# A change to a kernel

A Trainium2 kernel in raw Bass. Each change is traced through the code before it is run; then its result is given, and at the end why.

## The inputs

From the reference program:

~~~python
D_MODEL = 1024
BATCH = 1
SEQ = 1024
DEPTH = 1
NORM_EPS = 1e-6
RWKV_HEAD = 64
RWKV_HEADS = 8
RWKV_DIM = RWKV_HEADS * RWKV_HEAD
DECAY_LORA = 64
ICLR_LORA = 64
GATE_LORA = 160
GN_EPS = 64e-5
MLA_HEADS = 8
Q_LORA = 256
KV_LORA = 128
NOPE_DIM = 64
ROPE_DIM = 32
V_DIM = 64
ROPE_THETA = 10000.0
Q_BLOCK = 128
D_FF = 4 * D_MODEL
RWKV_SIZES = (RWKV_DIM, RWKV_DIM, RWKV_DIM, DECAY_LORA, ICLR_LORA, GATE_LORA)
RWKV_COLS = 3 * RWKV_DIM + DECAY_LORA + ICLR_LORA + GATE_LORA
IN_SIZES = (RWKV_COLS, Q_LORA, KV_LORA, ROPE_DIM, D_MODEL, D_MODEL)
IN_COLS = RWKV_COLS + Q_LORA + KV_LORA + ROPE_DIM + 2 * D_MODEL
kernel_name = 'hybrid_rwkv7_mla_gated_block'
_drawn_inputs = setup_inputs
def setup_inputs(seed: int = 0) -> dict:
    key = jax.random.key(seed)
    ks = jax.random.split(key, 32)
    f32 = jnp.float32
    L = DEPTH
    def nrm(k, shape, scale):
        return jax.random.normal(k, shape, f32) * scale
    def gain(k, shape):
        return 1.0 + 0.05 * jax.random.normal(k, shape, f32)
    return {
        'x': jax.random.normal(ks[0], (BATCH, SEQ, D_MODEL), f32),
        'positions': jnp.broadcast_to(jnp.arange(SEQ, dtype=jnp.int32)[None, :], (BATCH, SEQ)),
        'norm_mix': gain(ks[1], (L, D_MODEL)),
        'w_in': nrm(ks[2], (L, D_MODEL, IN_COLS), D_MODEL ** -0.5),
        'mu_shift': jax.random.uniform(ks[3], (L, RWKV_COLS), f32, 0.0, 1.0),
        'w0': jax.random.uniform(ks[4], (L, RWKV_DIM), f32, -6.0, 1.0),
        'w_up': nrm(ks[5], (L, DECAY_LORA, RWKV_DIM), 0.5 * DECAY_LORA ** -0.5),
        'a0': nrm(ks[6], (L, RWKV_DIM), 0.5),
        'a_up': nrm(ks[7], (L, ICLR_LORA, RWKV_DIM), 0.5 * ICLR_LORA ** -0.5),
        'g_up': nrm(ks[8], (L, GATE_LORA, RWKV_DIM), GATE_LORA ** -0.5),
        'k_k': 0.85 + 0.05 * jax.random.normal(ks[9], (L, RWKV_DIM), f32),
        'k_a': gain(ks[10], (L, RWKV_DIM)),
        'r_k': nrm(ks[11], (L, RWKV_HEADS, RWKV_HEAD), 0.1),
        'ln_w': gain(ks[12], (L, RWKV_DIM)),
        'ln_b': nrm(ks[13], (L, RWKV_DIM), 0.02),
        'w_o_rwkv': nrm(ks[14], (L, RWKV_DIM, D_MODEL), RWKV_DIM ** -0.5),
        'q_norm': gain(ks[15], (L, Q_LORA)),
        'w_uq': nrm(ks[16], (L, Q_LORA, MLA_HEADS * (NOPE_DIM + ROPE_DIM)), Q_LORA ** -0.5),
        'kv_norm': gain(ks[17], (L, KV_LORA)),
        'w_ukv': nrm(ks[18], (L, KV_LORA, MLA_HEADS * (NOPE_DIM + V_DIM)), KV_LORA ** -0.5),
        'w_o_mla': nrm(ks[19], (L, MLA_HEADS * V_DIM, D_MODEL), (MLA_HEADS * V_DIM) ** -0.5),
        'w_out': nrm(ks[20], (L, D_MODEL, D_MODEL), D_MODEL ** -0.5),
        'norm_ffn': gain(ks[21], (L, D_MODEL)),
        'w_ff_up': nrm(ks[22], (L, D_MODEL, D_FF), D_MODEL ** -0.5),
        'w_ff_down': nrm(ks[23], (L, D_FF, D_MODEL), D_FF ** -0.5),
        'norm_final': gain(ks[24], (D_MODEL,)),
    }
def setup_inputs(seed=0):
    import zlib
    import numpy as np
    out = dict(_drawn_inputs(seed))
    spreads = {}
    factors = {'w_up': 7.22,
     'k_k': 29.616,
     'k_a': 3.076,
     'ln_w': 17.054,
     'ln_b': 40.959,
     'q_norm': 8.0,
     'kv_norm': 8.0,
     'norm_ffn': 3.563,
     'r_k': 3.512}
    for name, (base, spread) in spreads.items():
        noise = np.random.default_rng([zlib.crc32(name.encode()), seed]).standard_normal(out[name].shape)
        drawn = base * np.exp(spread * noise) if base else spread * noise
        out[name] = jnp.asarray(drawn.astype(out[name].dtype))
    for name, factor in factors.items():
        out[name] = (out[name] * factor).astype(out[name].dtype)
    return out
~~~

## The kernel

This version passes the check below. Parts that the changes do not touch are left out, as marked.

~~~python
import numpy as np
import concourse.bass as bass
from concourse import mybir
from contextlib import ExitStack
F32, F32R, I32 = mybir.dt.float32, mybir.dt.float32r, mybir.dt.int32
ALU = mybir.AluOpType
ACT = mybir.ActivationFunctionType
AXX = mybir.AxisListType.X
P = 128
T, D, FF = 1024, 1024, 4096
NT, KD, NF = T // P, D // P, FF // P
HALF = 512
# ... lines 13 to 26 left out
NG = FF // (2 * P)
# ... lines 28 to 108 left out
UP_AT = {wp: n for n, wp in enumerate(UP_ORDER)}
# ... lines 110 to 112 left out
for _n, _wp in enumerate(UP_ORDER):
# ... lines 114 to 119 left out
ADDED = {cg: n + 1 for n, cg in enumerate(add_order())}
# ... lines 121 to 137 left out
def program(nc, a, out):
# ... lines 139 to 151 left out
    with ctx:
# ... lines 153 to 265 left out
        x_hi = (hT[1][:, 4:6, t0], hT[0][:, 4:6, t1])
        x_lo = (hT[1][:, 6:8, t0], hT[0][:, 6:8, t1])
        y_hi = (yh0[:], hT[1][:, 4:6, t1])
        y_lo = (yl0[:], hT[1][:, 6:8, t1])
        ylast = place(11, ("ylast_hi", [P, NG, HALF], F32R), ("ylast_lo", [P, NG, HALF], F32R))
        xlast = [x[:, 0:4, t1] for x in hT]
        wsm, = place(119, ("wsm", [P, HALF], F32))
        z_raw = [place(at, (f"z_raw{n}", [P, 2, HALF], F32))[0] for n, at in enumerate((107, 111, 119, 123))]
# ... lines 274 to 287 left out
        ps = [ctx.enter_context(nc.psum_tensor(f"bank{i}", [P, 512], F32)) for i in range(8)]
# ... lines 289 to 328 left out
        s_pe0 = sem("pT_first_evacuated")
        s_pe1 = sem("pT_second_evacuated")
        s_pv = sem("pv_done")
# ... lines 332 to 443 left out
        s_dh, s_dl = Again(s_pe0, 64), Again(s_pv, 32)
# ... lines 445 to 473 left out
        with nc.Block() as block:
            @block.sync
            def _(sp):
# ... lines 477 to 495 left out
                def store_chunk(w):
# ... lines 497 to 504 left out
                    elif n == NRC - 1:
                        sp.wait_ge(s_zl, 2)
                        for q in range(TAIL_STORES):
                            for m, src in enumerate((zhigh[q * TW:(q + 1) * TW, w % 2, 1:TQ + 1], zlow[q * TW:(q + 1) * TW, 0:TQ])):
# ... lines 509 to 620 left out
                for r, m in enumerate((0, 0, 1)):
# ... lines 622 to 676 left out
                def load_step(s):
# ... lines 678 to 680 left out
                    if s >= 2:
                        sp.wait_ge(*s_dl(down_splits(s - 3) + 2))
# ... lines 683 to 690 left out
                    if src_a is not None:
                        if two_sums and s % NS >= 4:
                            sp.wait_ge(*s_dl(down_splits(s - 2)))
# ... lines 694 to 744 left out
            def _(pool):
# ... lines 746 to 765 left out
                for w, sign in enumerate((-1.0, 1.0)):
# ... lines 767 to 795 left out
                for r in (0, CH):
                    for w, kind in enumerate((1, 0, 1)):
# ... lines 798 to 875 left out
            def _(act):
# ... lines 877 to 976 left out
                for n, (kind, g, j) in enumerate(OUTS):
# ... lines 978 to 1148 left out
                def tat_evac(i):
                    act.wait_ge(s_tam, i + 1)
                    for m, src in enumerate((ps[4][:, 0:256], ps[6][:, 256:512])):
# ... lines 1152 to 1353 left out
                def round_step(s):
# ... lines 1355 to 1363 left out
                    if q == len(DOWN) - 1:
                        nc.scalar.activation(x_hi[b][:, :, 0:3 * P], x_raw[b][:, :, 0:3 * P], ACT.Copy).then_inc(s_dh.sem, 1)
                        nc.scalar.activation(xlast[0][:, g // 4, (g % 4) * P:(g % 4 + 2) * P].rearrange("p (g t) -> p g t", t=P),
                                             x_raw[b][:, :, 3 * P:HALF], ACT.Copy).then_inc(s_dh.sem, 1)
                        return
                    nc.scalar.activation(x_hi[b], x_raw[b], ACT.Copy).then_inc(s_dh.sem, 1)
                    if DOWN[q][3] is not None:
                        act.wait_ge(*s_ys(down_sums(s)))
                    nc.scalar.activation(y_hi[b], yb_raw[b], ACT.Copy).then_inc(s_dh.sem, 1)
                def round_last(s):
                    g = 2 * (s % NS)
                    act.wait_ge(*s_ys(down_sums(s)))
                    nc.scalar.activation(ylast[0][:, g:g + 2, :], z_raw[s % 4][:], ACT.Copy).then_inc(s_dh.sem, 1)
# ... lines 1377 to 1451 left out
            def _(dve):
# ... lines 1453 to 1571 left out
                for n, (kind, g, j) in enumerate(OUTS):
# ... lines 1573 to 2070 left out
                def rest_step(s):
# ... lines 2072 to 2078 left out
                    dve.wait_ge(*s_dh(n + 1))
                    if q == len(DOWN) - 1:
                        g = 2 * (s % NS)
                        nc.vector.tensor_tensor(x_lo[b][:, :, 0:3 * P], x_raw[b][:, :, 0:3 * P], x_hi[b][:, :, 0:3 * P].bitcast(F32),
                                                ALU.subtract).then_inc(s_dl.sem, 1)
                        dve.wait_ge(*s_dh(n + 2))
                        hi, lo = [x[:, g // 4, (g % 4) * P:(g % 4 + 2) * P].rearrange("p (g t) -> p g t", t=P) for x in xlast]
                        nc.vector.tensor_tensor(lo, x_raw[b][:, :, 3 * P:HALF], hi.bitcast(F32), ALU.subtract).then_inc(s_dl.sem, 1)
                    else:
                        nc.vector.tensor_tensor(x_lo[b], x_raw[b], x_hi[b].bitcast(F32), ALU.subtract).then_inc(s_dl.sem, 1)
                        dve.wait_ge(*s_dh(n + 2))
                        nc.vector.tensor_tensor(y_lo[b], yb_raw[b], y_hi[b].bitcast(F32), ALU.subtract).then_inc(s_dl.sem, 1)
                def sum_last(s):
                    b = s % 2
                    dve.wait_ge(*s_dl(down_splits(s - 1) + 2))
                    dve.wait_ge(*s_ld[b](16 * down_loads(s)))
                    nc.vector.tensor_tensor(z_raw[s % 4][:], yb_raw[b], z_raw[s % 4][:], ALU.add).then_inc(s_ys.sem, 1)
                def rest_last(s):
                    g = 2 * (s % NS)
                    dve.wait_ge(*s_dh(down_splits(s + 2)))
                    nc.vector.tensor_tensor(ylast[1][:, g:g + 2, :], z_raw[s % 4][:], ylast[0][:, g:g + 2, :].bitcast(F32),
                                            ALU.subtract).then_inc(s_dl.sem, 1)
# ... lines 2101 to 2219 left out
            def _(pe):
# ... lines 2221 to 2235 left out
                def project_c(i, k0=0, k1=KD):
# ... lines 2237 to 2239 left out
                    for k in range(k0, k1):
# ... lines 2241 to 2243 left out
                        for m, (st, mv) in enumerate(((uT[0], wc_hi), (uT[1], wc_hi), (uT[0], wc_lo))):
                            ins = nc.tensor.matmul(ps[4 + i % 2][:, 0:CC], st[:, k, tok], mv[:, k, :],
# ... lines 2246 to 2268 left out
                def first_gate(g):
                    pe.wait_ge(s_wcl, KD + 1)
                    for k in range(KD):
                        for m, (st, mv) in enumerate(((ew_hi, uT[0]), (ew_lo, uT[0]), (ew_hi, uT[1]))):
                            ins = nc.tensor.matmul(ps[6 + g][:], st[:, k, :], mv[:, k, g * HALF:(g + 1) * HALF],
# ... lines 2274 to 2282 left out
                def project(n):
# ... lines 2284 to 2293 left out
                    if kind == "v":
                        tok = slice(j * P, (j + 1) * P)
                        terms = [(st[:, 2, tok], mv[:, 1, :]) for st, mv in ((cT[0], ukv_hi), (cT[1], ukv_hi), (cT[0], ukv_lo))]
                    elif kind == "k":
                        pe.wait_ge(s_ul, 3)
                        terms = [(st[:, 0, j * P:(j + 1) * P], mv[:, 2, g * HALF:(g + 1) * HALF])
                                 for st, mv in ((ukv_hi, cT[0]), (ukv_lo, cT[0]), (ukv_hi, cT[1]))]
                    else:
                        pe.wait_ge(s_ul, 2)
                        col = {"x": 2 * j * P, "rot": (2 * j + 1) * P, "q": (4 + j) * P}[kind]
                        terms = [(st[:, k, col:col + P], mv[:, k, g * HALF:(g + 1) * HALF]) for k in range(2)
                                 for st, mv in ((uq_hi, cT[0]), (uq_lo, cT[0]), (uq_hi, cT[1]))]
                    for m, (st, mv) in enumerate(terms):
                        ins = nc.tensor.matmul(bank[:], st, mv, start=(m == 0), stop=(m == len(terms) - 1))
# ... lines 2308 to 2374 left out
                def fill(bank, g, j0, j1):
                    for j in range(j0, j1):
                        k = j // 3
                        st, mv = ((fw_hi, uT[0]), (fw_lo, uT[0]), (fw_hi, uT[1]))[j % 3]
                        ins = nc.tensor.matmul(ps[bank][:], st[:, k, :], mv[:, k, g * HALF:(g + 1) * HALF],
# ... lines 2380 to 2425 left out
                def half_chunk(w, g):
# ... lines 2427 to 2437 left out
                    for k in range(KD):
                        for m, (st, mv) in enumerate(((w_hi, uT[0]), (w_lo, uT[0]), (w_hi, uT[1]))):
                            ins = nc.tensor.matmul(ps[2 * slot + g][:], st[:, slot, k, :], mv[:, k, g * HALF:(g + 1) * HALF],
# ... lines 2441 to 2519 left out
                tiles = ((0, 0), (1, 1), (0, 1), (1, 0))
                def naturals(i, c):
# ... lines 2522 to 2526 left out
                    for w, src in enumerate((ar[:, c, 0, tok], bT[:, c, tok], zk[:, c, tok], vT[:, i, c, :])):
                        ins = nc.tensor.transpose(ps[0][:, w * P:(w + 1) * P], src, ident[:])
                    ins.then_inc(s_tn, 1)
                def products(i, hs):
# ... lines 2531 to 2533 left out
                    for q in range(2):
                        c = 2 * hs + q
                        for h, m in tiles:
# ... lines 2537 to 2539 left out
                        for h, m in tiles:
# ... lines 2541 to 2568 left out
                def solve_a(i):
# ... lines 2570 to 2573 left out
                    for c in range(RC):
                        for m, h in tiles:
# ... lines 2576 to 2709 left out
                def branch(b, g, w, first=None):
                    src, sl = (yin, oin)[w], slice(g * HALF, (g + 1) * HALF)
                    for k in range(RC):
                        if first is not None:
                            pe.wait_ge(s_ctl, 6 + RC * first + k + 1)
                        for m, (st, mv_) in enumerate(((wo_hi, src[0]), (wo_lo, src[0]), (wo_hi, src[1]))):
                            ins = nc.tensor.matmul(ps[4 * b + 2 * g + w][:], st[:, b, w, k, :], mv_[:, k, sl],
# ... lines 2717 to 2755 left out
                def out_slice(n, k, parts=(0, 1, 2)):
                    i, sl = n // 2, slice((n % 2) * HALF, (n % 2 + 1) * HALF)
                    for m in parts:
                        st, mv_ = ((mg[0], wout_hi), (mg[1], wout_hi), (mg[0], wout_lo))[m]
                        ins = nc.tensor.matmul(ps[n % 4][:], st[:, k, i * P:(i + 1) * P], mv_[k][:, sl],
                                               start=(k == 0 and m == 0), stop=(k == KD - 1 and m == 2))
                    return ins
                pe.wait_ge(s_mgl, 2 * (KD - 1))
                for k in range(KD + 1):
                    if k < KD:
                        pe.wait_ge(s_wh, NW + k + 1)
                        if k == KD - 1:
                            pe.wait_ge(s_mgl, 2 * KD)
                        for n in range(2):
                            out_slice(n, k, (0, 1))
                    if k:
                        pe.wait_ge(s_wl, NW + k)
                        for n in range(2):
                            ins = out_slice(n, k - 1, (2,))
                            if k == KD:
                                ins.then_inc(s_hm, 1)
                for n in range(2, 2 * NT):
                    if n >= 4 and n % 2 == 0:
                        transpose_h(n // 2 - 2)
                    if n >= 4:
                        pe.wait_ge(s_h, n - 3)
                    for k in range(KD):
                        if n == 2 * NT - 1 and k == KD // 2:
                            transpose_h(NT - 2)
                        ins = out_slice(n, k)
                    ins.then_inc(s_hm, 1)
                def product(w, n, bank, place=None):
                    hi, lo = split[place or w]
                    pe.wait_ge(*s_upl(n + 1))
                    for k in range(4):
                        for m, (st, mv_) in enumerate(((hi, moving[w][0]), (lo, moving[w][0]), (hi, moving[w][1]))):
                            ins = nc.tensor.matmul(ps[bank][:], st[:, k, :], mv_[:, k, :], start=(k == 0 and m == 0), stop=(k == 3 and m == 2))
                    ins.then_inc(s_f, 1)
                def pair(g, par, n, first, more, rows=None):
                    if more:
                        pe.wait_ge(s_c1, g)
                        product("A11", n, (par + 1) % 2)
                        n = n + 1
                    if rows is not None:
                        pe.wait_ge(*s_hTl(rows))
                    if not first:
                        pe.wait_ge(s_add, 7 * g - 6)
                    product("A22", n, 6)
                    if more:
                        if not first:
                            pe.wait_ge(s_add, 7 * g - 5)
                        product("A12", n + 1, 7)
                        n = n + 1
                    pe.wait_ge(s_add, 7 * g - 4)
                    product("S2", n + 1, 2)
                    pe.wait_ge(s_add, 7 * g - 3)
                    product("S1", n + 2, 3)
                    pe.wait_ge(s_add, 7 * g - 2)
                    product("S4", n + 3, 4)
                    pe.wait_ge(s_add, ADDED["W", g - 1] if not more else 7 * g)
                    product("S3", n + 4, 5)
                pe.wait_ge(s_h, 2 * NT - 3)
                pe.wait_ge(*s_hTl(8))
                product("A11", 0, 0)
                pe.wait_ge(s_h, 2 * NT - 2)
                product("A11", 1, 1, "A22")
                transpose_h(NT - 1)
                pe.wait_ge(*s_hTl(17))
                product("A12", 2, 4)
                product("A12", 3, 5, "S3")
                pe.wait_ge(s_h, 2 * NT)
                pe.wait_ge(*s_hTl(19))
                product("S2", 4, 2)
                product("S1", 5, 3)
                pe.wait_ge(*s_hTl(20))
                pe.wait_ge(s_add, ADDED["C11", 0])
                product("S4", 6, 4)
                pe.wait_ge(*s_hTl(24))
                pe.wait_ge(s_add, ADDED["C11", 1])
                product("S3", 7, 5)
                pair(1, 1, 8, True, True, 28)
                with pe.Fori(1, NG // 2 - 1) as j:
                    pair(2 * j, 0, 14 * j + 1, False, True)
                    pair(2 * j + 1, 1, 14 * j + 8, False, True)
                pair(NG - 2, 0, UP_AT["A11", NG - 1], False, True)
                pair(NG - 1, 1, UP_AT["A22", NG - 2], False, False)
# ... lines 2842 to 2855 stand in the diff
                        pe.wait_ge(s_add, ADDED["Y", NG - 1])
                    elif q == 1:
                        pe.wait_ge(s_add, 7 * NG)
                    else:
                        pe.wait_ge(s_acc, down_adds(q - 2))
                    at = [down_splits(NS * q + g - 1) + 2 for g in range(NS)]
                    for g in range(2):
                        step(q, g, at[g], None, g == 0, False, range(4))
                    with pe.Fori(1, NS // 2 - 1) as j:
                        for g in range(2):
                            step(q, g, (at[4] - at[2]) * (j - 1) + at[2 + g], None, False, False, range(4))
                    for g in range(NS - 2, NS):
                        step(q, g % 2, at[g], None, False, g == NS - 1, range(4))
                q = len(DOWN) - 1
                pe.wait_ge(s_acc, down_adds(q - 2))
                for g in range(NS):
                    step(q, g % 2, down_splits(NS * q + g - 1) + 2, 2 * g, g == 0, g == NS - 1, range(3))
                pe.wait_ge(*s_dl(down_splits(ND - 1)))
                for g in range(NG):
                    x = [p[:, g // 4, (g % 4) * P:(g % 4 + 1) * P] for p in xlast]
                    y = [p[:, g, :] for p in ylast]
                    for m, (st, mv_) in enumerate(((x[0], y[0]), (x[1], y[0]), (x[0], y[1]))):
                        ins = nc.tensor.matmul(ps[3][:], st, mv_, start=(g == 0 and m == 0), stop=(g == NG - 1 and m == 2))
                ins.then_inc(s_dp.sem, 1)
_INS = ['x', 'positions', 'norm_mix', 'w_in', 'mu_shift', 'w0', 'w_up', 'a0', 'a_up', 'g_up', 'k_k', 'k_a', 'r_k', 'ln_w',
        'ln_b', 'w_o_rwkv', 'q_norm', 'w_uq', 'kv_norm', 'w_ukv', 'w_o_mla', 'w_out', 'norm_ffn', 'w_ff_up', 'w_ff_down',
        'norm_final']
def kernel(**inputs):
    import concourse.bacc as bacc
    from concourse.bass_utils import run_bass_kernel_spmd
    nc = bacc.Bacc("TRN2", target_bir_lowering=False, num_devices=1)
    arrays, aps = {}, {}
    for name in _INS:
        v = np.ascontiguousarray(inputs[name])
        arrays[f"in_{name}"] = v
        aps[name] = nc.dram_tensor(f"in_{name}", v.shape, mybir.dt.from_np(v.dtype), kind="ExternalInput").ap()
    out = nc.dram_tensor("out_0", (1, T, D), F32, kind="ExternalOutput").ap()
    program(nc, aps, out)
    r = run_bass_kernel_spmd(nc, [arrays], core_ids=[0])
    return r.results[0]["out_0"]
~~~

## The check

Each version is built for the chip and then run in the instruction-level simulator with its race detector on. The run must end, and the outputs must be finite and agree with the reference within bounds. A version can fail by a data race, a semaphore race, a deadlock, NaN or inf, wrong values, a read of memory that it has not written, or a refusal by the build. The simulator fills memory that was never written with NaN and refuses most reads of bytes that still belong to an earlier tile. The race detector takes semaphore waits and drains, with what follows from them, as order. Queue order serves between TensorE's matmuls and transposes, except in the row-tile case below; on another engine it does not order a compute instruction's write after an earlier compute instruction's read, whatever the distance. It also counts as data races, when nothing orders them, two engines on one PSUM bank and 32-partition quadrant, reads included; two matmuls from different row tiles of one tiling mode into one bank and quadrant; and two Pool instructions in which different Q7 cores both read or both write the same 16 partitions, the cores being counted from each operand's start partition. A wait on an engine's compute instruction covers its earlier compute instructions. Most reads of SBUF or PSUM bytes last written under another tensor's name are refused, padding included.

## Change 1, to the kernel above

~~~diff
--- before.py
+++ after.py
@@ -2842,14 +2842,19 @@
                 pe.wait_ge(s_add, ADDED["C21", NG - 2])
                 product("A22", len(UP_ORDER) - 1, 6)
                 def step(q, b, splits, done, start, stop, tiles):
-                    pe.wait_ge(*s_dl(splits))
-                    for t in tiles:
-                        for w in range(2):
-                            x = [p[b][:, w, t * P:(t + 1) * P] for p in (x_hi, x_lo)]
-                            y = [p[:, done + w, :] for p in ylast] if len(tiles) == 3 else [p[b][:, w, :] for p in (y_hi, y_lo)]
-                            for m, (st, mv_) in enumerate(((x[0], y[0]), (x[1], y[0]), (x[0], y[1]))):
-                                ins = nc.tensor.matmul(ps[4 * (q % 2) + t][:], st, mv_, start=(start and w == 0 and m == 0),
-                                                       stop=(stop and w == 1 and m == 2))
+                    pe.wait_ge(*s_dh(splits))
+                    pe.wait_ge(*s_dl(splits - 1))
+                    for ms in ((0, 1), (2,)):
+                        if 2 in ms:
+                            pe.wait_ge(*s_dl(splits))
+                        for t in tiles:
+                            for w in range(2):
+                                x = [p[b][:, w, t * P:(t + 1) * P] for p in (x_hi, x_lo)]
+                                y = [p[:, done + w, :] for p in ylast] if len(tiles) == 3 else [p[b][:, w, :] for p in (y_hi, y_lo)]
+                                for m in ms:
+                                    st, mv_ = ((x[0], y[0]), (x[1], y[0]), (x[0], y[1]))[m]
+                                    ins = nc.tensor.matmul(ps[4 * (q % 2) + t][:], st, mv_, start=(start and w == 0 and m == 0),
+                                                           stop=(stop and w == 1 and m == 2))
                     ins.then_inc(s_dp.sem, 1)
                 for q in range(len(DOWN) - 1):
                     if q == 0:
~~~

### Trace

1. The single hunk rewrites `step`.
   - The one wait `s_dl(splits)` becomes `s_dh(splits)` plus `s_dl(splits - 1)`.
   - The matmuls of a tile split into two sweeps: m = 0, 1 for all tiles and both w, then `s_dl(splits)`, then m = 2 for all tiles.
   - Touched: `x_hi`, `x_lo`, `y_hi`, `y_lo`, `ylast`, and banks `4 * (q % 2) + t`. The increment `s_dp` stays on the last matmul. Shapes and operand views do not change.

2. Who raises the two semaphores. In an ordinary `round_step`, ScalarE writes `x_hi[b]` and increments `s_dh`, then writes `y_hi[b]` and increments it again. In `rest_step`, VectorE waits `s_dh(n + 1)`, writes `x_lo[b]` with an `s_dl` increment, waits `s_dh(n + 2)`, then writes `y_lo[b]` with another. The line that sets n is left out. The old PE argument `down_splits(NS * q + g - 1) + 2` had to cover both splits of step NS*q + g, which fits n = down_splits(s - 1) and splits = n + 2.

3. First trip: q = 0, g = 0, and n = 0 if no split precedes.
   - splits is 2. The PE waits for count 2 on `s_dh`, so `x_hi[0]` and `y_hi[0]` are complete. It waits for count 1 on `s_dl`, so `x_lo[0]` is complete.
   - m = 0 reads x[0], y[0]: the hi halves, covered by `s_dh`.
   - m = 1 reads x[1], y[0]: `x_lo` covered by `s_dl(1)`, `y_hi` covered by `s_dh(2)`.
   - m = 2 reads x[0], y[1]: `y_lo`, covered by `s_dl(2)`, which stands before the first m = 2 matmul.
   - For g = 1, n = 2 gives `s_dh(4)`, `s_dl(3)`, `s_dl(4)`, and buffer b = 1 follows the same pattern.

4. Middle trip in the `Fori`. splits is `(at[4] - at[2]) * (j - 1) + at[2 + g]`. With two splits per step and n = 2s, j = 1 and g = 0 give step 2: `s_dh(6)`, `s_dl(5)`, `s_dl(6)`. At j = 2 the values rise by 4 for step 4. Is the loop expression legal in the new calls? `s_dl(splits)` already took it. `s_dh` is built by the same `Again`, and `splits - 1` is the arithmetic already used in `j - 1`. Closed by those lines.

5. Could an extra split shift the order, so that `splits - 1` names something other than `x_lo`? `rest_last(s)` waits `s_dh(down_splits(s + 2))`, the last count of step s + 2. Its own `s_dl` increment is therefore third in that step, behind n + 1 and n + 2. Where the extra split exists, a step goes x, y, ylast, and `down_splits(s - 1) + 2` still points at the second. `sum_last(s)` waits `s_dl(down_splits(s - 1) + 2)` before using the refilled `yb_raw[b]`, which agrees. `splits - 1` remains `x_lo`.

6. Last q, with three tiles. Split n + 1 is `x_hi[b][:, :, 0:3 * P]` and its rest; split n + 2 is the `xlast` piece.
   - Tiles 0 to 2 read only columns 0 to 383 of `x_hi`/`x_lo`, so `s_dl(splits - 1)` suffices for m = 1.
   - y is `ylast[done + w]`. Is its hi half complete under `s_dh(splits)`? It was complete under the old wait, which reached ScalarE only through VectorE's waits up to `s_dh(n + 2)`. The new direct wait for n + 2 covers the same ScalarE instructions and their predecessors.
   - Its lo half is read only by m = 2, after the full old wait.
   - Last trip g = NS - 1 uses `done` = 2 * (NS - 1), rows 14 and 15 with NG = 16 and NS = 8. The argument is unchanged.

7. What else did the old wait cover for the first sweep? The dropped VectorE coverage is the span from just after `x_lo` to `y_lo`. In the printed branch that span holds only `dve.wait_ge(*s_dh(n + 2))` and the `y_lo` subtract; in the last q it is the `xlast` subtract. Neither touches PSUM, so no bank reader loses its order. The wait for n + 2 is now made by the PE itself. Anything VectorE did before `x_lo` is still covered.

8. Bank ownership. Before q = 0 the PE waits `ADDED["Y", NG - 1]`, before q = 1 `7 * NG`, and from q = 2 `s_acc` with `down_adds(q - 2)`. All stand outside `step` and are untouched. The first sweep starts earlier only relative to `y_lo`, so no overlap with a PSUM reader opens.

9. Accumulation flags. For t = 0 at g = 0 the bank receives (w, m) = (0,0) with start, (0,1), (1,0), (1,1), and after the sweep (0,2), (1,2); stop comes only with (1,2) at g = NS - 1. Tiles t = 1 to 3 do the same in other banks. Could a later start clear an open group? The Trainium skill's PSUM page limits the clear to the 2 KiB bank that holds the output; each tile has its own bank, and start occurs once per bank per q. All six products are issued, two w times three m. Only the fp32 summation order differs.

10. Release of operands. `ins` after both sweeps is the last tile's w = 1, m = 2 matmul, and `s_dp` rises once per step as before. The TensorE page states that matmuls complete in program order, so this increment covers the earlier reads of `x_lo` and `y_hi` too. ScalarE's overwrite waits lie in left-out lines, but the count and meaning of `s_dp` are unchanged.

11. Semaphore reuse. `s_dh` is `s_pe0` with base 64, and `s_dl` is `s_pv` with base 32. The printed `s_dh` increments are all ScalarE's, and the `s_dl` ones all VectorE's, each in that engine's order. The new threshold `splits - 1` is met by the VectorE increment on `x_lo`, with no rival source. The earlier 64 increments of `s_pe0` are in left-out lines; VectorE already waits on the same counts.

12. Deadlock. Could `s_dh(splits)` depend on this PE step? `y_hi` waits on `s_ys` sums and printed conversions, and the old `s_dl(splits)` needed that same `s_dh(n + 2)`. No new dependency arises, so no cycle can form.

13. Weighing. No fault follows from the printed lines. The riskiest new access is the m = 1 read of `x_lo` with `y_hi` before `y_lo` is finished. It is closed by `pe.wait_ge(*s_dl(splits - 1))` with `pe.wait_ge(*s_dh(splits))`, given the x-then-y order of `rest_step`. The forecast is a pass, with residual doubt over the left-out definition of `down_splits` and the earlier use of `s_pe0`.

Verdict before the run: it passes the check (chance of passing: 91 in 100).

### Result

The version passed the check. It also gave the right result on a Trainium2 chip.

## Why change 1 passed

A near version failed with a data race:

~~~text
RaceCondition: Single-core race (core 0)
READ(mg_lo) without proper synchronization with prior op WRITE(mg_lo) which is Activation instruction #875, but this READ is only synchronized with Activation instructions through #874.
Prior Instruction I-3414 : ACT Activation out=[dt.float32r@mg_lo_set+4608:[[8192, 128], [1024, 2], [1, 512]]] in=[dt.float32@down_raw1_set+2048:[[8192, 128], [1024, 2], [1, 512]], 0, 1, 0] func=ActivationFunctionType.Copy  update:S[pT_first_evacuated]++1
[cut]
~~~

From that version to this one:

~~~diff
--- before.py
+++ after.py
@@ -2843,4 +2843,5 @@
                 product("A22", len(UP_ORDER) - 1, 6)
                 def step(q, b, splits, done, start, stop, tiles):
+                    pe.wait_ge(*s_dh(splits))
                     pe.wait_ge(*s_dl(splits - 1))
                     for ms in ((0, 1), (2,)):
~~~

The place most easily broken is the first sweep's read of `y_hi[b]`. It now runs before `pe.wait_ge(*s_dl(splits))`, the wait that covered that read indirectly: `rest_step` does `dve.wait_ge(*s_dh(n + 2))` before the subtract that raises the second `s_dl`. With only `s_dl(splits - 1)`, VectorE has waited no further than `dve.wait_ge(*s_dh(n + 1))`, so ScalarE is known complete through `x_hi[b]` but not through `y_hi[b]`.

The near version lacked just `pe.wait_ge(*s_dh(splits))`. Its message shows the result: the read is synchronized with Activation instructions through #874, while the write is #875, a Copy that updates `pT_first_evacuated`, the semaphore behind `s_dh`. The written pattern has 2 by 512 elements, which fits the `y_hi[b]` copy. The storage name `mg_lo` is bound in left-out lines, so that match is likely rather than printed.

In this version the direct wait covers the `y_hi` write, `s_dl(splits - 1)` covers `x_lo`, and `s_dl(splits)` stands before the m = 2 products that read `y_lo`. The rule, a read of another engine's write needs waits or drains that order it after that write, comes from the check and the message. Each bank still gets one start per q, so the PSUM page's bank-wide clear harms nothing.

The trace in hindsight. The forecast was right. Steps 3 and 13 decided it: m = 1 needs `x_lo` from `s_dl(splits - 1)` and `y_hi` from `s_dh(splits)`. Step 5 inferred the place of the ylast split from `rest_last`, and step 2 took n from a left-out line; the clean run settles both orders for the simulator. Steps 10 and 11 rested on left-out lines for the overwrite waits and the first 64 increments of `s_pe0`; the pass settles these there too, and the correct chip result agrees with them without proving every ordering.

To carry over. When a wait is lowered or moved later in a matmul sequence, list every operand it covered through the waits of the engine that raises its semaphore, and check that each early read has a wait reaching its writer.
